# Rework of the dilated-attention score stage: PSUM placement of the QK products, the bias tiles, and the bias-add evacuation in both attention loops

A Trainium2 kernel in Tile, reviewed for correctness before it was run.

## The reference

~~~python
import math
import jax, jax.numpy as jnp
from jax import lax
import numpy as np
D_MODEL = 1024
BATCH = 1
SEQ = 512
DEPTH = 1
N_MEM = 256
MEM_HEADS = 4
MEM_HEAD_DIM = 128
MEM_WIDTH = MEM_HEADS * MEM_HEAD_DIM
D_RNN = 3 * D_MODEL // 4
LRU_BLOCK = 64
N_LRU_BLOCKS = D_RNN // LRU_BLOCK
CONV_WIDTH = 4
LRU_C = 8.0
DIL_GROUPS = ((128, 1), (512, 4), (2048, 16))
N_DIL_GROUPS = len(DIL_GROUPS)
HEADS_PER_GROUP = 4
DIL_HEAD_DIM = 64
N_DIL_HEADS = N_DIL_GROUPS * HEADS_PER_GROUP
DIL_QKV_WIDTH = 3 * N_DIL_HEADS * DIL_HEAD_DIM
DIL_OUT_WIDTH = HEADS_PER_GROUP * DIL_HEAD_DIM
NUM_BUCKETS = 32
MAX_DISTANCE = 2048
N_BRANCHES = 3
D_FF = 4 * D_MODEL
EPS = 1e-6
NEG = -1e30
SPLITS = (D_RNN, 2 * D_RNN, 2 * D_RNN + DIL_QKV_WIDTH, 2 * D_RNN + DIL_QKV_WIDTH + MEM_WIDTH)
D_IN = 2 * D_RNN + DIL_QKV_WIDTH + MEM_WIDTH + N_BRANCHES * D_MODEL
kernel_name = "hybrid_rglru_dilated_attn_memxattn_block"
def _rmsnorm(x, g):
    x32 = x.astype(jnp.float32)
    y = x32 * lax.rsqrt(jnp.mean(x32 * x32, axis=-1, keepdims=True) + EPS)
    return (y * g.astype(jnp.float32)).astype(x.dtype)
def _t5_bucket(dist):
    max_exact = NUM_BUCKETS // 2
    df = jnp.maximum(dist, 1).astype(jnp.float32)
    large = max_exact + (jnp.log(df / max_exact) / math.log(MAX_DISTANCE / max_exact)
                         * (NUM_BUCKETS - max_exact)).astype(jnp.int32)
    large = jnp.minimum(large, NUM_BUCKETS - 1)
    return jnp.where(dist < max_exact, dist, large)
def _rg_lru(xc, w_a, b_a, w_x, b_x, lam):
    B, S, C = xc.shape
    xb = xc.reshape(B, S, N_LRU_BLOCKS, LRU_BLOCK)
    r = jax.nn.sigmoid((jnp.einsum('bshi,hij->bshj', xb, w_a).reshape(B, S, C) + b_a).astype(jnp.float32))
    i = jax.nn.sigmoid((jnp.einsum('bshi,hij->bshj', xb, w_x).reshape(B, S, C) + b_x).astype(jnp.float32))
    log_a = -LRU_C * r * jax.nn.softplus(-lam.astype(jnp.float32))
    a = jnp.exp(log_a)
    mult = jnp.sqrt(-jnp.expm1(2.0 * log_a))
    b = mult * (i * xc.astype(jnp.float32))
    def combine(left, right):
        a1, b1 = left
        a2, b2 = right
        return a1 * a2, a2 * b1 + b2
    _, h = lax.associative_scan(combine, (a, b), axis=1)
    return h
def _dilated_group(q, k, v, table_g, dilation, span):
    B, S, H, Dh = q.shape
    L = S // dilation
    nb = -(-L // span)
    Lp = nb * span
    def to_blocks(t):
        t = t.reshape(B, L, dilation, H, Dh).transpose(0, 2, 3, 1, 4)
        t = jnp.pad(t, ((0, 0), (0, 0), (0, 0), (0, Lp - L), (0, 0)))
        return t.reshape(B, dilation, H, nb, span, Dh)
    def with_prev(t):
        prev = jnp.pad(t, ((0, 0), (0, 0), (0, 0), (1, 0), (0, 0), (0, 0)))[:, :, :, :-1]
        return jnp.concatenate([prev, t], axis=-2)
    qb = to_blocks(q)
    kk = with_prev(to_blocks(k))
    vv = with_prev(to_blocks(v))
    qi = jnp.arange(span)[:, None]
    kj = jnp.arange(2 * span)[None, :]
    off = qi + span - kj
    valid = (off >= 0) & (off <= span)
    mask = valid[None] & ((jnp.arange(nb)[:, None, None] > 0) | (kj >= span)[None])
    bucket = _t5_bucket(jnp.maximum(off, 0) * dilation)
    bias = jnp.transpose(table_g.astype(jnp.float32)[bucket], (2, 0, 1))
    s = jnp.einsum('brhnqc,brhnkc->brhnqk', qb, kk) * (DIL_HEAD_DIM ** -0.5) + bias[None, None, :, None]
    s = jnp.where(mask[None, None, None], s, NEG)
    m = jnp.max(s, axis=-1, keepdims=True)
    p = jnp.exp(s - m)
    den = jnp.sum(p, axis=-1)
    o = jnp.einsum('brhnqk,brhnkc->brhnqc', p, vv) / den[..., None]
    lse = m[..., 0] + jnp.log(den)
    o = o.reshape(B, dilation, H, Lp, Dh)[:, :, :, :L].transpose(0, 3, 1, 2, 4).reshape(B, S, H, Dh)
    lse = lse.reshape(B, dilation, H, Lp)[:, :, :, :L].transpose(0, 3, 1, 2).reshape(B, S, H)
    return o, lse
def setup_inputs(seed: int = 0) -> dict:
    key = jax.random.key(seed)
    ks = jax.random.split(key, 24)
    f32 = jnp.float32
    def nrm(k, shape, fan_in):
        return jax.random.normal(k, shape, f32) * (fan_in ** -0.5)
    def gain(k, n):
        return 1.0 + 0.05 * jax.random.normal(k, (n,), f32)
    u = jax.random.uniform(ks[11], (D_RNN,), f32, 0.9, 0.999)
    sig = u ** (1.0 / LRU_C)
    lam = jnp.log(sig) - jnp.log1p(-sig)
    return {
        "x": jax.random.normal(ks[0], (BATCH, SEQ, D_MODEL), f32),
        "mem": jax.random.normal(ks[1], (BATCH, N_MEM, D_MODEL), f32),
        "g_mix": gain(ks[2], D_MODEL),
        "w_in": nrm(ks[3], (D_MODEL, D_IN), D_MODEL),
        "b_gate": 0.01 * jax.random.normal(ks[4], (N_BRANCHES * D_MODEL,), f32),
        "conv_w": nrm(ks[5], (CONV_WIDTH, D_RNN), CONV_WIDTH),
        "conv_b": 0.01 * jax.random.normal(ks[6], (D_RNN,), f32),
        "w_rg_a": nrm(ks[7], (N_LRU_BLOCKS, LRU_BLOCK, LRU_BLOCK), LRU_BLOCK),
        "b_rg_a": 0.01 * jax.random.normal(ks[8], (D_RNN,), f32),
        "w_rg_x": nrm(ks[9], (N_LRU_BLOCKS, LRU_BLOCK, LRU_BLOCK), LRU_BLOCK),
        "b_rg_x": 0.01 * jax.random.normal(ks[10], (D_RNN,), f32),
        "lru_lambda": lam,
        "w_lru_out": nrm(ks[12], (D_RNN, D_MODEL), D_RNN),
        "rel_bias": 0.1 * jax.random.normal(ks[13], (NUM_BUCKETS, N_DIL_HEADS), f32),
        "w_dil_out": nrm(ks[14], (DIL_OUT_WIDTH, D_MODEL), DIL_OUT_WIDTH),
        "g_mem": gain(ks[15], D_MODEL),
        "w_mem_kv": nrm(ks[16], (D_MODEL, 2 * MEM_WIDTH), D_MODEL),
        "w_mem_out": nrm(ks[17], (MEM_WIDTH, D_MODEL), MEM_WIDTH),
        "w_out": nrm(ks[18], (D_MODEL, D_MODEL), D_MODEL),
        "g_mlp": gain(ks[19], D_MODEL),
        "w_mlp_in": nrm(ks[20], (D_MODEL, D_FF), D_MODEL),
        "w_mlp_out": nrm(ks[21], (D_FF, D_MODEL), D_FF),
        "g_final": gain(ks[22], D_MODEL),
    }
def reference(x, mem, g_mix, w_in, b_gate, conv_w, conv_b, w_rg_a, b_rg_a, w_rg_x, b_rg_x,
              lru_lambda, w_lru_out, rel_bias, w_dil_out, g_mem, w_mem_kv, w_mem_out, w_out,
              g_mlp, w_mlp_in, w_mlp_out, g_final):
    B, S, D = x.shape
    dt = x.dtype
    f32 = jnp.float32
    mem_n = _rmsnorm(mem, g_mem)
    for _ in range(DEPTH):
        h = _rmsnorm(x, g_mix)
        proj = h @ w_in
        x_lru, gate_lru, qkv, q_mem, gates = jnp.split(proj, SPLITS, axis=-1)
        xc = lax.conv_general_dilated(x_lru, conv_w[:, None, :].astype(x_lru.dtype), window_strides=(1,),
                                      padding=[(CONV_WIDTH - 1, 0)], dimension_numbers=('NWC', 'WIO', 'NWC'),
                                      feature_group_count=D_RNN) + conv_b
        hl = _rg_lru(xc, w_rg_a, b_rg_a, w_rg_x, b_rg_x, lru_lambda)
        y_lru = (jax.nn.gelu(gate_lru.astype(f32)) * hl).astype(dt) @ w_lru_out
        qkv = qkv.astype(f32).reshape(B, S, 3, N_DIL_GROUPS, HEADS_PER_GROUP, DIL_HEAD_DIM)
        outs, lses = [], []
        for g, (window, dil) in enumerate(DIL_GROUPS):
            o_g, lse_g = _dilated_group(qkv[:, :, 0, g], qkv[:, :, 1, g], qkv[:, :, 2, g],
                                        rel_bias[:, g * HEADS_PER_GROUP:(g + 1) * HEADS_PER_GROUP],
                                        dil, window // dil)
            outs.append(o_g)
            lses.append(lse_g)
        alpha = jax.nn.softmax(jnp.stack(lses, axis=0), axis=0)
        o_dil = jnp.sum(alpha[..., None] * jnp.stack(outs, axis=0), axis=0)
        y_dil = o_dil.reshape(B, S, DIL_OUT_WIDTH).astype(dt) @ w_dil_out
        kv = (mem_n @ w_mem_kv).astype(f32).reshape(B, N_MEM, 2, MEM_HEADS, MEM_HEAD_DIM)
        qm = q_mem.astype(f32).reshape(B, S, MEM_HEADS, MEM_HEAD_DIM)
        sm = jnp.einsum('bqhc,bkhc->bhqk', qm, kv[:, :, 0]) * (MEM_HEAD_DIM ** -0.5)
        pm = jax.nn.softmax(sm, axis=-1)
        om = jnp.einsum('bhqk,bkhc->bqhc', pm, kv[:, :, 1]).reshape(B, S, MEM_WIDTH)
        y_mem = om.astype(dt) @ w_mem_out
        gt = jax.nn.sigmoid((gates + b_gate).astype(f32)).reshape(B, S, N_BRANCHES, D)
        merged = (gt[:, :, 0] * y_lru.astype(f32) + gt[:, :, 1] * y_dil.astype(f32)
                  + gt[:, :, 2] * y_mem.astype(f32)).astype(dt)
        x = x + merged @ w_out
        hm = _rmsnorm(x, g_mlp)
        x = x + jnp.square(jax.nn.relu(hm @ w_mlp_in)) @ w_mlp_out
    return _rmsnorm(x, g_final)
_drawn_inputs = setup_inputs
def setup_inputs(seed=0):
    import zlib
    import numpy as np
    out = dict(_drawn_inputs(seed))
    spreads = {}
    factors = {'g_mix': 2.949,
     'b_gate': 23.781,
     'conv_b': 3.254,
     'b_rg_a': 64.0,
     'b_rg_x': 57.903,
     'rel_bias': 6.605,
     'g_mem': 8.0,
     'g_mlp': 4.768}
    for name, (base, spread) in spreads.items():
        noise = np.random.default_rng([zlib.crc32(name.encode()), seed]).standard_normal(out[name].shape)
        drawn = base * np.exp(spread * noise) if base else spread * noise
        out[name] = __import__('jax').numpy.asarray(drawn.astype(out[name].dtype))
    for name, factor in factors.items():
        out[name] = (out[name] * factor).astype(out[name].dtype)
    return out
~~~

## The kernel before

This version failed with a data race:

~~~text
PsumBankConflict: PSUM bank conflict (core 0): PE WRITE(ps_1167) and the earlier PE WRITE(ps_1167) both use PSUM bank 2, partitions 0-31, and nothing orders them: the earlier instruction is PE instruction #553 and engine PE is only synchronized with PE instructions through #432. PSUM collision: two Tensor Engine matmuls from different row tiles (stationary operands at SBUF partitions 0 and 64, tiling mode 64x128) write the same PSUM bank quadrant (partitions 0-127 and 0-127) without ordering. The PE array runs different row tiles of one tiling mode concurrently; on trn2 this is NRT error 1004 (PSUM_COLLISION) at 4 or more fp32 columns per matmul and silently wrong sums at 1-2 columns. Order the two with a semaphore wait, or put them on different banks. (neuron-cc's scheduler fences such pairs, in a pass concourse does not run; Tile serializes the accesses to each PSUM bank.)
Prior Instruction I-1168 :  PE Matmult wait:S[Activation_49]>=97 out=[dt.float32@ps_1167_set+128:[[512, 128], [1, 128]]] in=[dt.float32@k_1019_set:[[512, 64], [1, 128]], dt.float32@q_955_set:[[512, 64], [1, 128]]] start_tensor_calc=True stop_tensor_calc=True tile_size=(64, 128) tile_position=(0, 0) 
Current Instruction I-1169 :  PE Matmult out=[dt.float32@ps_1167_set+384:[[512, 128], [1, 128]]] in=[dt.float32@k_1019_set+32768:[[512, 64], [1, 128]], dt.float32@q_955_set+32768:[[512, 64], [1, 128]]] start_tensor_calc=True stop_tensor_calc=True tile_size=(64, 128) tile_position=(64, 0)  update:S[PE_49]+=2
~~~

~~~python
import math
from contextlib import ExitStack
import numpy as np
import concourse.bass as bass
import concourse.tile as tile
from concourse import mybir
from concourse._compat import with_exitstack
from concourse.masks import make_identity
F32 = mybir.dt.float32
F32R = mybir.dt.float32r
AF = mybir.ActivationFunctionType
ALU = mybir.AluOpType
AX = mybir.AxisListType
P = 128
S = 512
D = 1024
KT = D // P
NT = S // P
D_RNN = 768
NC_LRU = D_RNN // P
D_FF = 4096
N_MEM = 256
HPG = 4
HD = 64
EPS = 1e-6
NEG = -1e30
O_LRU = 0
O_GELU = D_RNN
O_Q = 2 * D_RNN
O_K = O_Q + 768
O_V = O_K + 768
O_QM = O_V + 768
O_G = O_QM + 512
NUM_BUCKETS = 32
MAX_DISTANCE = 2048
def _bucket(dist):
    max_exact = NUM_BUCKETS // 2
    df = np.maximum(dist, 1).astype(np.float32)
    large = max_exact + (np.log(df / np.float32(max_exact)) / np.float32(math.log(MAX_DISTANCE / max_exact))
                         * np.float32(NUM_BUCKETS - max_exact)).astype(np.int32)
    large = np.minimum(large, NUM_BUCKETS - 1)
    return np.where(dist < max_exact, dist, large)
def _bucket_onehots():
    oh = np.zeros((NUM_BUCKETS + 1, 3, 384), np.float32)
    m = np.arange(384)
    for g in range(3):
        if g == 0:
            off = 255 - m
            valid = (off >= 0) & (off <= 128)
            dist = off
        elif g == 1:
            off = 127 - m
            valid = off >= 0
            dist = 4 * off
        else:
            off = 127 - m
            valid = (off >= 0) & (off % 4 == 0)
            dist = 4 * off
        b = _bucket(np.maximum(dist, 0))
        for j in m:
            oh[b[j] if valid[j] else NUM_BUCKETS, g, j] = 1.0
    return oh
def _head_select():
    s = np.zeros((HPG, 2, P), np.float32)
    for hp in range(2):
        for p in range(P):
            s[2 * hp + p // HD, hp, p] = 1.0
    return s
@with_exitstack
def hybrid_block(ctx: ExitStack, tc: tile.TileContext, x, mem, g_mix, w_in, b_gate, conv_w, conv_b,
                 w_rg_a, b_rg_a, w_rg_x, b_rg_x, lru_lambda, w_lru_out, rel_bias, w_dil_out, g_mem,
                 w_mem_kv, w_mem_out, w_out, g_mlp, w_mlp_in, w_mlp_out, g_final, onehot, headsel, out):
    nc = tc.nc
    V, A, PE, G = nc.vector, nc.scalar, nc.tensor, nc.gpsimd
    cst = ctx.enter_context(tc.tile_pool(name="cst", bufs=1))
    big = ctx.enter_context(tc.tile_pool(name="big", bufs=1))
    wp = ctx.enter_context(tc.tile_pool(name="wp", bufs=1))
    sm = ctx.enter_context(tc.tile_pool(name="sm", bufs=1))
    pp = ctx.enter_context(tc.tile_pool(name="pp", bufs=8, space=bass.MemoryType.PSUM))
    dp = ctx.enter_context(tc.tile_pool(name="dp", bufs=1, space=bass.MemoryType.DRAM))
    def psum():
        return pp.tile([P, 512], F32, name="ps", tag="ps")
    def f(t):
        return t.bitcast(F32)
    def split_w(src, n1, n2):
        hi = wp.tile([P, n1, n2], F32R, name="whi", tag="whi", bufs=5)
        A.activation(hi, src, AF.Copy)
        lo = wp.tile([P, n1, n2], F32R, name="wlo", tag="wlo", bufs=5)
        V.tensor_sub(lo, src, f(hi))
        return hi, lo
    def raw_tile(n1, n2):
        return wp.tile([P, n1, n2], F32, name="raw", tag="raw", bufs=2)
    def cols(w, c0, n, k0=0, nk=None):
        nk = (w.shape[0] // P) if nk is None else nk
        return w[k0 * P:(k0 + nk) * P, c0:c0 + n].rearrange("(k p) n -> p k n", p=P)
    def slab(parts):
        raw = raw_tile(KT, 256)
        if parts[0][0] is parts[1][0] and parts[0][1] + P == parts[1][1]:
            nc.sync.dma_start(raw, cols(parts[0][0], parts[0][1], 256))
        else:
            for i, (w, c0) in enumerate(parts):
                nc.sync.dma_start(raw[:, :, i * P:(i + 1) * P], cols(w, c0, P))
        return [split_w(raw[:, :, i * P:(i + 1) * P], KT, P) for i in range(len(parts))]
    def mm3(ps, w, act, nk, k0=0, first=True, last=True):
        whi, wlo = w
        for k in range(nk):
            ah, al = act(k)
            PE.matmul(ps, whi[:, k0 + k, :], ah, start=first and k == 0, stop=False)
            PE.matmul(ps, whi[:, k0 + k, :], al, start=False, stop=False)
            PE.matmul(ps, wlo[:, k0 + k, :], ah, start=False, stop=last and k == nk - 1)
    ident = cst.tile([P, P], F32, name="ident")
    make_identity(nc, ident)
    nhalf = cst.tile([P, 1], F32, name="nhalf")
    V.memset(nhalf, -0.5)
    hT = (big.tile([P, KT, S], F32R, name="hT_hi", tag="hT_hi"),
          big.tile([P, KT, S], F32R, name="hT_lo", tag="hT_lo"))
    def rstd_of(xt, sq, tag):
        ss = sm.tile([P, 1], F32, name="ss", tag="ss" + tag, bufs=2)
        A.activation(sq, xt, AF.Square, accum_out=ss)
        ms = sm.tile([P, 1], F32, name="ms", tag="ms" + tag, bufs=2)
        V.tensor_scalar(ms, ss, 1.0 / D, EPS, op0=ALU.mult, op1=ALU.add)
        rs = sm.tile([P, 1], F32, name="rs", tag="rs" + tag, bufs=2)
        G.tensor_tensor(rs, ms, nhalf, op=ALU.pow)
        return rs
    def norm_T(xt, hn, gb, dst, t, tag):
        rs = rstd_of(xt, hn, tag)
        V.scalar_tensor_tensor(hn, xt, rs, gb, op0=ALU.mult, op1=ALU.mult)
        for half in range(2):
            ps = psum()
            for k in range(4):
                c = half * 4 + k
                PE.transpose(ps[:, k * P:(k + 1) * P], hn[:, c * P:(c + 1) * P], ident)
            pv = ps.rearrange("p (k n) -> p k n", k=4)
            hv = dst[0][:, half * 4:half * 4 + 4, t * P:(t + 1) * P]
            A.activation(hv, pv, AF.Copy)
            V.tensor_sub(dst[1][:, half * 4:half * 4 + 4, t * P:(t + 1) * P], pv, f(hv))
    def bcast(dst, g):
        G.dma_start(dst, bass.AP(tensor=g.tensor, offset=g.offset, ap=[[0, P], [1, D]]))
    xr = x.rearrange("o (t p) d -> p (o t) d", p=P)
    with tc.tile_pool(name="start", bufs=1) as st:
        gb = st.tile([P, D], F32, name="gb")
        xs = []
        for t in range(NT):
            xt = st.tile([P, D], F32, name=f"x{t}")
            (A if t % 2 else nc.sync).dma_start(xt, xr[:, t])
            xs.append(xt)
        bcast(gb, g_mix)
        for t in range(NT):
            hn = st.tile([P, D], F32, name="hn", bufs=2)
            norm_T(xs[t], hn, gb, hT, t, "x")
        vrow = st.tile([72, P], F32, name="vrow")
        G.dma_start(vrow[0:24], conv_w.rearrange("j (c p) -> (j c) p", p=P))
        for r0, v in ((24, conv_b), (30, b_rg_a), (36, b_rg_x), (42, lru_lambda), (48, b_gate)):
            n = v.shape[0] // P
            G.dma_start(vrow[r0:r0 + n], v.rearrange("(c p) -> c p", p=P))
        vec = cst.tile([P, 72], F32, name="vec")
        ps = psum()
        PE.transpose(ps[:, 0:72], vrow, ident[:72, :72])
        V.tensor_copy(vec, ps[:, 0:72])
        vh = cst.tile([P, 72], F32, name="vh")
        V.tensor_scalar(vh, vec, 0.5, None, op0=ALU.mult)
    def hmov(k):
        return hT[0][:, k, :], hT[1][:, k, :]
    sp2 = cst.tile([P, NC_LRU], F32, name="sp2")
    lam = vec[:, 42:48]
    def tiny(name):
        return sm.tile([P, NC_LRU], F32, name=name)
    ng, ab, ee, zz, z2, acc = (tiny(n) for n in ("ng", "ab", "ee", "zz", "z2", "acc"))
    V.tensor_scalar(ng, lam, -1.0, None, op0=ALU.mult)
    V.tensor_tensor(ab, ng, lam, op=ALU.max)
    A.activation(ee, ab, AF.Exp, scale=-1.0)
    V.tensor_scalar(zz, ee, 2.0, None, op0=ALU.add)
    V.reciprocal(zz, zz)
    V.tensor_mul(zz, zz, ee)
    V.tensor_mul(z2, zz, zz)
    V.tensor_scalar(acc, z2, 1.0 / 17, 1.0 / 15, op0=ALU.mult, op1=ALU.add)
    for n in (13, 11, 9, 7, 5, 3, 1):
        V.tensor_mul(acc, acc, z2)
        V.tensor_scalar(acc, acc, 1.0 / n, None, op0=ALU.add)
    V.tensor_mul(acc, acc, zz)
    V.tensor_scalar(ng, ng, 0.0, 2.0, op0=ALU.max, op1=ALU.mult)
    V.scalar_tensor_tensor(sp2, acc, 4.0, ng, op0=ALU.mult, op1=ALU.add)
    ylru = []
    lru = ctx.enter_context(ExitStack())
    lp = lru.enter_context(tc.tile_pool(name="lru", bufs=1))
    rg_raw = raw_tile(2 * NC_LRU, P)
    V.memset(rg_raw, 0.0)
    for m, w in ((0, w_rg_a), (1, w_rg_x)):
        for e in range(2):
            wv = w.rearrange("(c e) i j -> e i c j", e=2)
            G.dma_start(rg_raw[e * HD:(e + 1) * HD, m * NC_LRU:(m + 1) * NC_LRU, e * HD:(e + 1) * HD], wv[e])
    rg_hi = lp.tile([P, 2 * NC_LRU, P], F32R, name="rg_hi")
    rg_lo = lp.tile([P, 2 * NC_LRU, P], F32R, name="rg_lo")
    A.activation(rg_hi, rg_raw, AF.Copy)
    V.tensor_sub(rg_lo, rg_raw, f(rg_hi))
    def t512(name, bufs=1, dt=F32):
        return lp.tile([P, S], dt, name=name, bufs=bufs)
    def lru_in(c):
        wx, wg = slab([(w_in, O_LRU + c * P), (w_in, O_GELU + c * P)])
        px = psum()
        mm3(px, wx, hmov, KT)
        xl = lp.tile([P, S + 3], F32, name="xl", bufs=1)
        V.memset(xl[:, 0:3], 0.0)
        A.activation(xl[:, 3:], px, AF.Copy)
        pg = psum()
        mm3(pg, wg, hmov, KT)
        gl = t512("gl", 2)
        A.activation(gl, pg, AF.Copy)
        u = t512("u")
        A.activation(u, gl, AF.Square)
        V.tensor_scalar(u, u, 0.044715, 1.0, op0=ALU.mult, op1=ALU.add)
        V.tensor_mul(u, u, gl)
        A.activation(u, u, AF.Tanh, scale=math.sqrt(2.0 / math.pi))
        V.scalar_tensor_tensor(gl, u, 1.0, gl, op0=ALU.add, op1=ALU.mult)
        xc = t512("xc", 2)
        V.tensor_scalar(xc, xl[:, 0:S], vec[:, c:c + 1], vec[:, 24 + c:25 + c], op0=ALU.mult, op1=ALU.add)
        for j in range(1, 4):
            V.scalar_tensor_tensor(xc, xl[:, j:j + S], vec[:, 6 * j + c:6 * j + c + 1], xc,
                                   op0=ALU.mult, op1=ALU.add)
        xh = t512("xh", 2, F32R)
        A.activation(xh, xc, AF.Copy)
        xlo = t512("xlo", 2, F32R)
        V.tensor_sub(xlo, xc, f(xh))
        return xc, xh, xlo, gl
    def lru_gate(c, xc, xh, xlo, gl):
        pr, pi = psum(), psum()
        for m, p_ in ((0, pr), (1, pi)):
            i = m * NC_LRU + c
            PE.matmul(p_, rg_hi[:, i, :], xh, start=True, stop=False)
            PE.matmul(p_, rg_hi[:, i, :], xlo, start=False, stop=False)
            PE.matmul(p_, rg_lo[:, i, :], xh, start=False, stop=True)
        tt = t512("tt", 2)
        A.activation(tt, pr, AF.Tanh, bias=vh[:, 30 + c:31 + c], scale=0.5)
        ti = t512("ti")
        A.activation(ti, pi, AF.Tanh, bias=vh[:, 36 + c:37 + c], scale=0.5)
        A.activation(tt, tt, AF.Tanh, bias=sp2[:, c:c + 1], scale=sp2[:, c:c + 1])
        V.scalar_tensor_tensor(xc, ti, 1.0, xc, op0=ALU.add, op1=ALU.mult)
        return tt, xc, gl
    def lru_scan(c, tt, bx, gl):
        rc = t512("rc", 1)
        V.tensor_scalar(rc, tt, 1.0, None, op0=ALU.add)
        V.reciprocal(rc, rc)
        sq = t512("sq", 1)
        A.activation(sq, tt, AF.Sqrt)
        V.scalar_tensor_tensor(tt, tt, 1.0, rc, op0=ALU.subtract, op1=ALU.mult, reverse0=True)
        V.tensor_mul(sq, sq, rc)
        V.tensor_mul(sq, sq, bx)
        V.tensor_tensor_scan(rc, tt, sq, 0.0, op0=ALU.mult, op1=ALU.add)
        V.scalar_tensor_tensor(gl, gl, 0.5, rc, op0=ALU.mult, op1=ALU.mult)
        y = big.tile([P, 2, S], F32R, name="y", tag="y4", bufs=6)
        yh, yl = y[:, 0, :], y[:, 1, :]
        A.activation(yh, gl, AF.Copy)
        V.tensor_sub(yl, gl, f(yh))
        ylru.append((yh, yl))
    pend = {}
    pend[0] = lru_in(0)
    for c in range(NC_LRU):
        if c + 1 < NC_LRU:
            pend[c + 1] = lru_in(c + 1)
        s_ = lru_gate(c, *pend.pop(c))
        lru_scan(c, *s_)
    def q2k(name):
        return big.tile([P, S], F32, name=name, tag="q", bufs=12)
    def qk_proj(g):
        res = {}
        for nm, o in (("q", O_Q), ("k", O_K)):
            ws = slab([(w_in, o + g * 256), (w_in, o + g * 256 + P)])
            res[nm] = []
            for w in ws:
                ps = psum()
                mm3(ps, w, hmov, KT)
                t_ = q2k(nm)
                sc = 0.125 if nm == "q" else 1.0
                if g == 0:
                    A.activation(t_, ps, AF.Copy, scale=sc)
                else:
                    A.activation(t_.rearrange("p (r i) -> p r i", r=4), ps.rearrange("p (i r) -> p r i", r=4),
                                 AF.Copy, scale=sc)
                res[nm].append(t_)
        return res["q"], res["k"]
    def v_proj(g):
        vt = big.tile([P, 4, 256], F32, name="vt", tag="V", bufs=3)
        raw = raw_tile(KT, 256)
        nc.sync.dma_start(raw, cols(w_in, O_V + g * 256, 256))
        ws = [split_w(raw[:, i * 4:(i + 1) * 4, :], 4, 256) for i in range(2)]
        for t in range(4):
            ps = psum()
            for k in range(KT):
                hi, lo = ws[k // 4]
                if g == 0:
                    sl = slice(t * P, (t + 1) * P)
                else:
                    sl = slice(t, S, 4)
                ah, al = hT[0][:, k, sl], hT[1][:, k, sl]
                PE.matmul(ps[:, 0:256], ah, hi[:, k % 4, :], start=k == 0, stop=False)
                PE.matmul(ps[:, 0:256], ah, lo[:, k % 4, :], start=False, stop=False)
                PE.matmul(ps[:, 0:256], al, hi[:, k % 4, :], start=False, stop=k == KT - 1)
            A.activation(vt[:, t, :], ps[:, 0:256], AF.Copy)
        return vt
    lru.close()
    with tc.tile_pool(name="att", bufs=1) as ap_:
        oh = ap_.tile([NUM_BUCKETS + 1, 3, 384], F32, name="oh", tag="pr", bufs=3)
        G.dma_start(oh, onehot)
        rb = cst.tile([NUM_BUCKETS + 1, 12], F32, name="rb")
        V.memset(rb, NEG)
        G.dma_start(rb[0:NUM_BUCKETS], rel_bias)
        hs = cst.tile([HPG, 2, P], F32, name="hs")
        G.dma_start(hs, headsel)
        bvec = ap_.tile([HPG, 3, 384], F32, name="bvec", tag="pr", bufs=3)
        for g in range(3):
            ps = psum()
            PE.matmul(ps[0:HPG, 0:384], rb[:, g * HPG:(g + 1) * HPG], oh[:, g, :], start=True, stop=True)
            V.tensor_copy(bvec[:, g, :], ps[0:HPG, 0:384])
        bd = dp.tile([HPG, 3, 384], F32, name="bd")
        G.dma_start(bd, bvec)
        bw = dp.tile([P, HPG * 3 * 384], F32, name="bw")
        G.dma_start(bw, bass.AP(tensor=bd.tensor, offset=bd.offset, ap=[[0, P], [1, HPG * 3 * 384]]))
        T = []
        for g, n in ((0, 256), (1, P), (2, P)):
            t_ = ap_.tile([P, HPG, n], F32, name=f"T{g}")
            G.dma_start(t_, bass.AP(tensor=bw.tensor, offset=bw.offset + g * 384 + 127,
                                    ap=[[HPG * 3 * 384 - 1, P], [3 * 384, HPG], [1, n]]))
            T.append(t_)
        def softmax_stats(sc, nb, mz, i):
            V.tensor_reduce(mz[:, 0, i, :], sc, axis=AX.X, op=ALU.max)
            nm = sm.tile([P, HPG], F32, name="nm", tag="nm", bufs=3)
            V.tensor_scalar(nm, mz[:, 0, i, :], -1.0, None, op0=ALU.mult)
            for h in range(HPG):
                A.activation(sc[:, h, :], sc[:, h, :], AF.Exp, bias=nm[:, h:h + 1],
                             accum_out=mz[:, 1, i, h:h + 1])
        def hrow(tl, h, sl):
            e = h % 2
            return tl[h // 2][e * HD:(e + 1) * HD, sl]
        def p_T(pt, groups):
            res = []
            for i, four in enumerate(groups):
                ps = psum()
                for j, s_ in enumerate(four):
                    PE.transpose(ps[:, j * P:(j + 1) * P], s_, ident)
                t_ = ap_.tile([P, 4, P], F32, name="pT", bufs=3)
                pv = ps.rearrange("p (j n) -> p j n", j=4)
                n = len(four)
                if i % 2:
                    V.tensor_copy(t_[:, :n], pv[:, :n])
                else:
                    A.activation(t_[:, :n], pv[:, :n], AF.Copy)
                res.append(t_)
            return res
        def stats_T(mz, permute):
            st_ = ap_.tile([HPG, 2, S], F32, name="stT", bufs=2)
            for w in range(2):
                ps = psum()
                for i in range(4):
                    PE.transpose(ps[0:HPG, i * P:(i + 1) * P], mz[:, w, i, :], ident)
                if permute:
                    V.tensor_copy(st_[:, w].rearrange("p (i r) -> p r i", r=4),
                                  ps[0:HPG].rearrange("p (r i) -> p r i", r=4))
                else:
                    V.tensor_copy(st_[:, w], ps[0:HPG])
            return st_
        q0, k0 = qk_proj(0)
        v0 = v_proj(0)
        mzA = ap_.tile([P, 2, 4, HPG], F32, name="mzA")
        PA = []
        oA = [psum(), psum()]
        for b in range(4):
            pr = ap_.tile([P, HPG, 256], F32, name="pr", bufs=3)
            j0 = 0 if b else P
            for hp in range(2):
                ps = psum()
                pv = ps.rearrange("p (h n) -> p h n", h=2)
                for e in range(2):
                    h = 2 * hp + e
                    PE.matmul(pv[:, e, j0:], hrow(q0, h, slice(b * P, (b + 1) * P)),
                              hrow(k0, h, slice((b - 1) * P + j0, (b + 1) * P)), start=True, stop=True)
                V.tensor_add(pr[:, 2 * hp:2 * hp + 2, j0:], pv[:, :, j0:], T[0][:, 2 * hp:2 * hp + 2, j0:])
            softmax_stats(pr[:, :, j0:], 256 - j0, mzA, b)
            halves = ((1,) if b == 0 else (0, 1))
            pts = p_T(pr, [[pr[:, h, hf * P:(hf + 1) * P] for h in range(HPG)] for hf in halves])
            for i, hf in enumerate(halves):
                for h in range(HPG):
                    PE.matmul(oA[h // 2][(h % 2) * HD:(h % 2 + 1) * HD, b * P:(b + 1) * P],
                              v0[:, b - 1 + hf, h * HD:(h + 1) * HD], pts[i][:, h, :],
                              start=i == 0, stop=i == len(halves) - 1)
        oAs = []
        for hp in range(2):
            t_ = ap_.tile([P, S], F32, name="oAs", bufs=2)
            A.activation(t_, oA[hp], AF.Copy)
            oAs.append(t_)
        sA = stats_T(mzA, False)
        q1, k1 = qk_proj(1)
        q2, k2 = qk_proj(2)
        v1 = v_proj(1)
        v2 = v_proj(2)
        mzB = ap_.tile([P, 2, 4, HPG], F32, name="mzB")
        oB = [psum(), psum()]
        for r in range(4):
            pr = ap_.tile([P, HPG, 2, P], F32, name="pr", tag="pr", bufs=3)
            sl = slice(r * P, (r + 1) * P)
            for g, (qq, kk) in enumerate(((q1, k1), (q2, k2))):
                ps = psum()
                for h in range(HPG):
                    PE.matmul(ps[:, h * P:(h + 1) * P], hrow(qq, h, sl), hrow(kk, h, sl), start=True, stop=True)
                V.tensor_add(pr[:, :, g, :], ps.rearrange("p (h n) -> p h n", h=HPG), T[1 + g])
            softmax_stats(pr.rearrange("p h g n -> p h (g n)"), 256, mzB, r)
            pts = p_T(pr, [[pr[:, h, g, :] for h in range(HPG)] for g in range(2)])
            for g, vv in enumerate((v1, v2)):
                for h in range(HPG):
                    PE.matmul(oB[h // 2][(h % 2) * HD:(h % 2 + 1) * HD, sl],
                              vv[:, r, h * HD:(h + 1) * HD], pts[g][:, h, :], start=g == 0, stop=g == 1)
        oBs = []
        for hp in range(2):
            t_ = ap_.tile([P, S], F32, name="oBs", bufs=2)
            A.activation(t_.rearrange("p (i r) -> p r i", r=4), oB[hp].rearrange("p (r i) -> p r i", r=4), AF.Copy)
            oBs.append(t_)
        sB = stats_T(mzB, True)
        M = ap_.tile([HPG, S], F32, name="M")
        V.tensor_tensor(M, sA[:, 0], sB[:, 0], op=ALU.max)
        for s_ in (sA, sB):
            V.tensor_sub(s_[:, 0], s_[:, 0], M)
            A.activation(s_[:, 0], s_[:, 0], AF.Exp)
            V.tensor_mul(s_[:, 1], s_[:, 1], s_[:, 0])
        V.tensor_add(M, sA[:, 1], sB[:, 1])
        V.reciprocal(M, M)
        odil = []
        for s_ in (sA, sB):
            V.tensor_mul(s_[:, 0], s_[:, 0], M)
        for hp in range(2):
            for s_, o_ in ((sA, oAs[hp]), (sB, oBs[hp])):
                ps = psum()
                PE.matmul(ps, hs[:, hp, :], s_[:, 0, :], start=True, stop=True)
                V.tensor_mul(o_, o_, ps)
            V.tensor_add(oAs[hp], oAs[hp], oBs[hp])
            oh_ = big.tile([P, S], F32R, name="odh", tag="q", bufs=12)
            A.activation(oh_, oAs[hp], AF.Copy)
            ol_ = big.tile([P, S], F32R, name="odl", tag="q", bufs=12)
            V.tensor_sub(ol_, oAs[hp], f(oh_))
            odil.append((oh_, ol_))
    omem = []
    with tc.tile_pool(name="mem", bufs=1) as mp:
        gb = mp.tile([P, D], F32, name="gbm")
        bcast(gb, g_mem)
        mT = (mp.tile([P, KT, N_MEM], F32R, name="mT_hi"), mp.tile([P, KT, N_MEM], F32R, name="mT_lo"))
        mr = mem.rearrange("o (t p) d -> p (o t) d", p=P)
        for t in range(2):
            mt = mp.tile([P, D], F32, name="mt", bufs=1)
            G.dma_start(mt, mr[:, t])
            hn = mp.tile([P, D], F32, name="hnm", bufs=1)
            norm_T(mt, hn, gb, mT, t, "m")
        qm = []
        for s_ in range(2):
            for w in slab([(w_in, O_QM + s_ * 256), (w_in, O_QM + s_ * 256 + P)]):
                ps = psum()
                mm3(ps, w, hmov, KT)
                t_ = mp.tile([P, S], F32, name="qm", bufs=4)
                A.activation(t_, ps, AF.Copy)
                qm.append(t_)
        km = []
        for s_ in range(2):
            for w in slab([(w_mem_kv, s_ * 256), (w_mem_kv, s_ * 256 + P)]):
                ps = psum()
                mm3(ps[:, 0:N_MEM], w, lambda k: (mT[0][:, k, :], mT[1][:, k, :]), KT)
                t_ = mp.tile([P, N_MEM], F32, name="km", bufs=4)
                V.tensor_copy(t_, ps[:, 0:N_MEM])
                km.append(t_)
        vps = [psum(), psum()]
        for kh in range(2):
            raw = raw_tile(4, 512)
            nc.sync.dma_start(raw, cols(w_mem_kv, 512, 512, kh * 4, 4))
            for kk in range(2):
                hi, lo = split_w(raw[:, kk * 2:kk * 2 + 2, :], 2, 512)
                for j in range(2):
                    k = kh * 4 + kk * 2 + j
                    for mc in range(2):
                        ah, al = (mT[i][:, k, mc * P:(mc + 1) * P] for i in range(2))
                        PE.matmul(vps[mc], ah, hi[:, j, :], start=k == 0, stop=False)
                        PE.matmul(vps[mc], ah, lo[:, j, :], start=False, stop=False)
                        PE.matmul(vps[mc], al, hi[:, j, :], start=False, stop=k == KT - 1)
        vm = []
        for mc in range(2):
            t_ = mp.tile([P, 512], F32, name="vm", bufs=2)
            A.activation(t_, vps[mc], AF.Copy)
            vm.append(t_)
        scale = 1.0 / math.sqrt(128.0)
        for h in range(4):
            pT = [mp.tile([P, S], F32, name="pTm", bufs=2) for _ in range(2)]
            pps = [psum(), psum()]
            for t in range(NT):
                ps = psum()
                PE.matmul(ps[:, 0:N_MEM], qm[h][:, t * P:(t + 1) * P], km[h], start=True, stop=True)
                mx = sm.tile([P, 1], F32, name="mx", bufs=3)
                V.tensor_reduce(mx, ps[:, 0:N_MEM], axis=AX.X, op=ALU.max)
                V.tensor_scalar(mx, mx, -scale, None, op0=ALU.mult)
                pr = mp.tile([P, N_MEM], F32, name="prm", bufs=2)
                zz_ = sm.tile([P, 1], F32, name="zm", bufs=3)
                A.activation(pr, ps[:, 0:N_MEM], AF.Exp, bias=mx, scale=scale, accum_out=zz_)
                V.reciprocal(zz_, zz_)
                V.tensor_scalar(pr, pr, zz_, None, op0=ALU.mult)
                for mc in range(2):
                    PE.transpose(pps[mc][:, t * P:(t + 1) * P], pr[:, mc * P:(mc + 1) * P], ident)
            for mc in range(2):
                if mc:
                    V.tensor_copy(pT[mc], pps[mc])
                else:
                    A.activation(pT[mc], pps[mc], AF.Copy)
            ps = psum()
            for mc in range(2):
                PE.matmul(ps, vm[mc][:, h * P:(h + 1) * P], pT[mc], start=mc == 0, stop=mc == 1)
            oh_ = big.tile([P, S], F32R, name="omh", tag="q", bufs=12)
            A.activation(oh_, ps, AF.Copy)
            ol_ = big.tile([P, S], F32R, name="oml", tag="q", bufs=12)
            V.tensor_sub(ol_, ps, f(oh_))
            omem.append((oh_, ol_))
    ep = ctx.enter_context(tc.tile_pool(name="ep", bufs=1))
    def act_tile(name):
        return ep.tile([P, S], F32R, name=name, tag="act", bufs=20)
    def tmp(name, bufs=1):
        return ep.tile([P, S], F32, name=name, bufs=bufs)
    branches = (ylru, odil, omem)
    merged = []
    for c2 in range(KT // 2):
        gw = [slab([(w_in, O_G + b * D + c2 * 256), (w_in, O_G + b * D + c2 * 256 + P)]) for b in range(3)]
        raw = raw_tile(KT, 256)
        nc.sync.dma_start(raw[:, 0:6], cols(w_lru_out, c2 * 256, 256))
        nc.sync.dma_start(raw[:, 6:8], cols(w_dil_out, c2 * 256, 256))
        raw2 = raw_tile(4, 256)
        nc.sync.dma_start(raw2, cols(w_mem_out, c2 * 256, 256))
        for e in range(2):
            c = 2 * c2 + e
            pgs = []
            for b in range(3):
                ps = psum()
                mm3(ps, gw[b][e], hmov, KT)
                pgs.append(ps)
            wa = split_w(raw[:, :, e * P:(e + 1) * P], KT, P)
            wm = split_w(raw2[:, :, e * P:(e + 1) * P], 4, P)
            m = tmp("m", 1)
            for b, (w, k0, n) in enumerate(((wa, 0, 6), (wa, 6, 2), (wm, 0, 4))):
                ps = psum()
                mm3(ps, w, lambda k: branches[b][k], n, k0=k0)
                tg = tmp("tg", 2)
                A.activation(tg, pgs[b], AF.Tanh, bias=vh[:, 48 + 8 * b + c:49 + 8 * b + c], scale=0.5)
                if b == 0:
                    V.scalar_tensor_tensor(m, tg, 1.0, ps, op0=ALU.add, op1=ALU.mult)
                else:
                    V.scalar_tensor_tensor(tg, tg, 1.0, ps, op0=ALU.add, op1=ALU.mult)
                    V.tensor_add(m, m, tg)
            mh = act_tile("mh")
            A.activation(mh, m, AF.Copy, scale=0.5)
            ml = act_tile("ml")
            V.scalar_tensor_tensor(ml, m, 0.5, f(mh), op0=ALU.mult, op1=ALU.subtract)
            merged.append((mh, ml))
    x2 = {}
    gbm = big.tile([P, D], F32, name="gbmlp", tag="V", bufs=3)
    bcast(gbm, g_mlp)
    for nh in range(2):
        ws = []
        for kh in range(2):
            raw = raw_tile(4, 512)
            nc.sync.dma_start(raw, cols(w_out, nh * 512, 512, kh * 4, 4))
            ws += [split_w(raw[:, kk * 2:kk * 2 + 2, :], 2, 512) for kk in range(2)]
        acc_ = [psum() for _ in range(NT)]
        def step(t, k):
            hi, lo = ws[k // 2]
            mh, ml = merged[k]
            sl = slice(t * P, (t + 1) * P)
            PE.matmul(acc_[t], mh[:, sl], hi[:, k % 2, :], start=k == 0, stop=False)
            PE.matmul(acc_[t], mh[:, sl], lo[:, k % 2, :], start=False, stop=False)
            PE.matmul(acc_[t], ml[:, sl], hi[:, k % 2, :], start=False, stop=k == KT - 1)
        for a_ in range(4 * KT):
            if nh == 0:
                step(a_ % 4, a_ // 4)
            else:
                step(a_ // KT, a_ % KT)
        for t in range(NT):
            if nh == 0:
                x2[t] = big.tile([P, D], F32, name="x2", tag="y4", bufs=6)
                G.dma_start(x2[t], xr[:, t])
            V.tensor_add(x2[t][:, nh * 512:(nh + 1) * 512], x2[t][:, nh * 512:(nh + 1) * 512], acc_[t])
    hmT = (big.tile([P, KT, S], F32R, name="hmT_hi", tag="hT_hi"),
           big.tile([P, KT, S], F32R, name="hmT_lo", tag="hT_lo"))
    for t in range(NT):
        hn = big.tile([P, D], F32, name="hnx", tag="V", bufs=3)
        norm_T(x2[t], hn, gbm, hmT, t, "h")
    def hmmov(k):
        return hmT[0][:, k, :], hmT[1][:, k, :]
    def mlp_in(q):
        act = []
        for s_ in range(4):
            c0 = q * 1024 + s_ * 256
            for w in slab([(w_mlp_in, c0), (w_mlp_in, c0 + P)]):
                ps = psum()
                mm3(ps, w, hmmov, KT)
                r = tmp("m", 1)
                A.activation(r, ps, AF.Relu)
                i = len(act)
                if i < 3:
                    ah = big.tile([P, S], F32R, name="ah", tag="q", bufs=12)
                    al = big.tile([P, S], F32R, name="al", tag="q", bufs=12)
                else:
                    ah, al = act_tile("ah"), act_tile("al")
                A.activation(ah, r, AF.Square)
                s2 = tmp("tg", 2)
                V.tensor_mul(s2, r, r)
                V.tensor_sub(al, s2, f(ah))
                act.append((ah, al))
        return act
    gbf = big.tile([P, D], F32, name="gbf", tag="V", bufs=3)
    bcast(gbf, g_final)
    outr = out.rearrange("o (t p) d -> p (o t) d", p=P)
    def mlp_out(q, act):
        for nh in range(2):
            ws = []
            for kh in range(2):
                raw = raw_tile(4, 512)
                nc.sync.dma_start(raw, cols(w_mlp_out, nh * 512, 512, q * 8 + kh * 4, 4))
                ws += [split_w(raw[:, kk * 2:kk * 2 + 2, :], 2, 512) for kk in range(2)]
            acc_ = [psum() for _ in range(NT)]
            def step(t, k):
                hi, lo = ws[k // 2]
                ah, al = act[k]
                sl = slice(t * P, (t + 1) * P)
                PE.matmul(acc_[t], ah[:, sl], hi[:, k % 2, :], start=k == 0, stop=False)
                PE.matmul(acc_[t], ah[:, sl], lo[:, k % 2, :], start=False, stop=False)
                PE.matmul(acc_[t], al[:, sl], hi[:, k % 2, :], start=False, stop=k == KT - 1)
            last = q == 3 and nh == 1
            for a_ in range(4 * KT):
                if last:
                    step(a_ // KT, a_ % KT)
                else:
                    step(a_ % 4, a_ // 4)
            for t in range(NT):
                V.tensor_add(x2[t][:, nh * 512:(nh + 1) * 512], x2[t][:, nh * 512:(nh + 1) * 512], acc_[t])
                if last:
                    hn = big.tile([P, D], F32, name="hnx", tag="V", bufs=3)
                    rs = rstd_of(x2[t], hn, "f")
                    V.scalar_tensor_tensor(hn, x2[t], rs, gbf, op0=ALU.mult, op1=ALU.mult)
                    nc.sync.dma_start(outr[:, t], hn)
    acts = {0: mlp_in(0)}
    for q in range(4):
        if q + 1 < 4:
            acts[q + 1] = mlp_in(q + 1)
        mlp_out(q, acts.pop(q))
_INS = ["x", "mem", "g_mix", "w_in", "b_gate", "conv_w", "conv_b", "w_rg_a", "b_rg_a", "w_rg_x", "b_rg_x",
        "lru_lambda", "w_lru_out", "rel_bias", "w_dil_out", "g_mem", "w_mem_kv", "w_mem_out", "w_out",
        "g_mlp", "w_mlp_in", "w_mlp_out", "g_final"]
_OUTS = [((1, 512, 1024), "float32")]
def kernel(**inputs):
    import concourse.bacc as _bacc
    from concourse.bass_utils import run_bass_kernel_spmd as _run
    nc = _bacc.Bacc("TRN2", target_bir_lowering=False, num_devices=1)
    arrays, args = {}, []
    consts = {"onehot": _bucket_onehots(), "headsel": _head_select()}
    for name in _INS + list(consts):
        a = np.ascontiguousarray(consts[name] if name in consts else inputs[name])
        arrays[f"in_{name}_dram"] = a
        args.append(nc.dram_tensor(f"in_{name}_dram", a.shape, mybir.dt.from_np(a.dtype), kind="ExternalInput").ap())
    for i, (shape, dtype) in enumerate(_OUTS):
        dt = mybir.dt.from_np(np.dtype(dtype))
        args.append(nc.dram_tensor(f"out_{i}_dram", shape, dt, kind="ExternalOutput").ap())
    with tile.TileContext(nc) as tc:
        hybrid_block(tc, *args)
    r = _run(nc, [arrays], core_ids=[0])
    return r.results[0]["out_0_dram"]
~~~

## The change

The QK matmuls of even and odd heads contract over 64 rows that sit at SBUF partitions 0-63 and 64-127, so they run as different row tiles of the PE array. The change gives each head parity its own PSUM bank in both the local-window loop and the dilated loop, so a bank only ever receives one row tile. The bias-add then evacuates one parity at a time into every second head of `pr`. The biases of groups 1 and 2 are merged into one tile, `T12`, so that a single add covers both groups.

~~~diff
--- before.py
+++ after.py
@@ -314,14 +314,13 @@
         bd = dp.tile([HPG, 3, 384], F32, name="bd")
         G.dma_start(bd, bvec)
         bw = dp.tile([P, HPG * 3 * 384], F32, name="bw")
         G.dma_start(bw, bass.AP(tensor=bd.tensor, offset=bd.offset, ap=[[0, P], [1, HPG * 3 * 384]]))
-        T = []
-        for g, n in ((0, 256), (1, P), (2, P)):
-            t_ = ap_.tile([P, HPG, n], F32, name=f"T{g}")
+        T0 = ap_.tile([P, HPG, 256], F32, name="T0")
+        T12 = ap_.tile([P, HPG, 2, P], F32, name="T12")
+        for g, n, t_ in ((0, 256, T0), (1, P, T12[:, :, 0, :]), (2, P, T12[:, :, 1, :])):
             G.dma_start(t_, bass.AP(tensor=bw.tensor, offset=bw.offset + g * 384 + 127,
                                     ap=[[HPG * 3 * 384 - 1, P], [3 * 384, HPG], [1, n]]))
-            T.append(t_)
         def softmax_stats(sc, nb, mz, i):
             V.tensor_reduce(mz[:, 0, i, :], sc, axis=AX.X, op=ALU.max)
             nm = sm.tile([P, HPG], F32, name="nm", tag="nm", bufs=3)
             V.tensor_scalar(nm, mz[:, 0, i, :], -1.0, None, op0=ALU.mult)
@@ -365,16 +364,14 @@
         oA = [psum(), psum()]
         for b in range(4):
             pr = ap_.tile([P, HPG, 256], F32, name="pr", bufs=3)
             j0 = 0 if b else P
-            for hp in range(2):
-                ps = psum()
-                pv = ps.rearrange("p (h n) -> p h n", h=2)
-                for e in range(2):
-                    h = 2 * hp + e
-                    PE.matmul(pv[:, e, j0:], hrow(q0, h, slice(b * P, (b + 1) * P)),
-                              hrow(k0, h, slice((b - 1) * P + j0, (b + 1) * P)), start=True, stop=True)
-                V.tensor_add(pr[:, 2 * hp:2 * hp + 2, j0:], pv[:, :, j0:], T[0][:, 2 * hp:2 * hp + 2, j0:])
+            pvs = [psum().rearrange("p (h n) -> p h n", h=2) for _ in range(2)]
+            for h in range(HPG):
+                PE.matmul(pvs[h % 2][:, h // 2, j0:], hrow(q0, h, slice(b * P, (b + 1) * P)),
+                          hrow(k0, h, slice((b - 1) * P + j0, (b + 1) * P)), start=True, stop=True)
+            for e in range(2):
+                V.tensor_add(pr[:, e::2, j0:], pvs[e][:, :, j0:], T0[:, e::2, j0:])
             softmax_stats(pr[:, :, j0:], 256 - j0, mzA, b)
             halves = ((1,) if b == 0 else (0, 1))
             pts = p_T(pr, [[pr[:, h, hf * P:(hf + 1) * P] for h in range(HPG)] for hf in halves])
             for i, hf in enumerate(halves):
@@ -396,13 +393,14 @@
         oB = [psum(), psum()]
         for r in range(4):
             pr = ap_.tile([P, HPG, 2, P], F32, name="pr", tag="pr", bufs=3)
             sl = slice(r * P, (r + 1) * P)
+            pvs = [psum().rearrange("p (h g n) -> p h g n", h=2, g=2) for _ in range(2)]
             for g, (qq, kk) in enumerate(((q1, k1), (q2, k2))):
-                ps = psum()
                 for h in range(HPG):
-                    PE.matmul(ps[:, h * P:(h + 1) * P], hrow(qq, h, sl), hrow(kk, h, sl), start=True, stop=True)
-                V.tensor_add(pr[:, :, g, :], ps.rearrange("p (h n) -> p h n", h=HPG), T[1 + g])
+                    PE.matmul(pvs[h % 2][:, h // 2, g, :], hrow(qq, h, sl), hrow(kk, h, sl), start=True, stop=True)
+            for e in range(2):
+                V.tensor_add(pr[:, e::2], pvs[e], T12[:, e::2])
             softmax_stats(pr.rearrange("p h g n -> p h (g n)"), 256, mzB, r)
             pts = p_T(pr, [[pr[:, h, g, :] for h in range(HPG)] for g in range(2)])
             for g, vv in enumerate((v1, v2)):
                 for h in range(HPG):
~~~

## The check

The check is the build for the chip, then a run in the instruction-level simulator with its race detector on. The run must end, and the outputs must be finite and agree with the reference within bounds. The ways it can end:

A. it passes
B. a data race: two accesses to the same memory (SBUF, PSUM or DRAM) that nothing orders, a PSUM bank conflict among them
C. a semaphore race: a wait that different increments can meet, or an increment or clear that is not ordered with a wait and can change what the wait sees
D. deadlock or hang: instructions wait on each other for ever, whether the build finds the cycle, the simulator stops, or the run times out
E. NaN or inf turns up in an output or on the way
F. wrong values: finite, but they differ from the reference by more than the check allows
G. a read of memory that was never written or still holds another tile's data, or an access out of bounds
H. the build refuses the kernel: no space, an operand or instruction that the hardware rules do not allow, or a check of the builder such as low-precision accumulation
I. the chip stops the program with an error

## The review, before the run

**Row tiles per PSUM bank (the earlier fault).** `hrow` puts head h at partitions `(h % 2) * 64`, so the row tile is fixed by parity.
- In the first loop the target is `pvs[h % 2][:, h // 2, j0:]`. Heads 0 and 2 go to bank 0 from row 0, and heads 1 and 3 go to bank 1 from row 64.
- In the second loop the target is `pvs[h % 2][:, h // 2, g, :]`. Each bank gets four matmuls, all from one row tile, at columns 0, 256, 128 and 384.

No bank sees two row tiles before it is evacuated. When a slot is recycled, the next first write waits for the `V.tensor_add` that read it, and that add waited for the PE.

**Other sub-array matmuls.**
- The PV products into `oA` and `oB` use 128 rows and 64 columns. They differ only in column tile, on disjoint partitions, which the Trainium skill's PSUM page allows in one bank.
- The `rb` matmul (K=33) and the `hs` matmul (K=4) start at partition 0, one per bank.
- Everything else contracts over the whole partition range or is a single transpose per bank.

**Accumulate bits.** Each QK matmul has `start=True, stop=True` on its own columns. A later start in the bank clears bits, not data. In `oA[0]`, heads 0 and 1 have groups open together, but in quadrants 0-1 and 2-3. The PSUM page gives the zero region as bank × written quadrants, so `start=i == 0` on head 1 does not disturb head 0. The next column block starts only after both halves of the previous one.

**PSUM slots.** At the peak of one trip there are two `pvs`, two `p_T` banks and two `oA` or `oB` banks, six of `bufs=8`. `oA` and `oB` take slots only at their first PV write. The `pvs` banks need only the bias add to be freed, so no cycle forms.

**Head order and shapes.**
- `pvs[e][:, 0]` is head e and `pvs[e][:, 1]` is head e+2. That is what `pr[:, e::2, ...]`, `T0[:, e::2, ...]` and `T12[:, e::2]` select.
- The second add is [128, 2, 2, 128] on all three operands: three free dimensions, with one input from PSUM.
- Stepped slices already occur in `slice(t, S, 4)`, and open-ended ones in `xl[:, 3:]`.

**Bias tiles.** Row p, column n of a bias tile is entry `127 - p + n`.
- For group 0 the offset is 128 + p − n; for the others it is p − n. Both match the reference. The largest index is 382, below 384.
- `T12[:, :, 0, :]` is group 1, and `enumerate` gives g=0 to `(q1, k1)`, so the pairing agrees.
- The two DMAs interleave without sharing bytes, as the two-part `slab` loads already do. The add reads both halves and so depends on both DMAs.
- SBUF use is unchanged: `T12` is 4 KiB per partition, against two tiles of 2 KiB.

**Uninitialised data.** For b=0, `j0` is 128. Only `pr[:, :, 128:]` is written, and `halves = (1,)` reads only that. `mzA` and `mzB` are filled for all four trips before `stats_T`.

**Numerics.** Merging groups by log-sum-exp equals one softmax over their joined scores, so sharing a maximum for groups 1 and 2 is right. Group 2 in residue-mod-4 layout needs `off % 4 == 0` and distance `4 * off`, as coded. Masked scores near −1e30 exponentiate to 0, and every row keeps its diagonal.

**Later, unchanged code.**
- Memory attention, gates, merge and MLP were traced for layout and are consistent.
- V and A reads of one bank are chained by data: `ol_` needs `oh_`, and the Exp needs `mx`.
- The `q` tag peaks at 12 of 12 and `act` at 20 of 20.
- The six gate splits exceed `bufs=5` for `whi`, but the sixth copy waits only for a PE matmul that is already ready.

**Least trusted place.** The PV accumulation `start=i == 0` with two heads open in one bank relies on quadrant-wise clearing. Next comes the hand-built `bass.AP` on `bw`, where the ordering depends on tracking through `bw.tensor`. Neither is altered by this change.

Chances: A 85%, B 5%, C 1%, D 2%, E 1%, F 3%, G 1%, H 1%, I 1%.

Forecast: A

## The result

The version passed the check.

## Why

**The row tiles.** The earlier run decides what had to change. Its message shows two matmuls from stationary operands at partitions 0 and 64 writing one bank, at columns 128 and 384. Those columns fit the old line `PE.matmul(pv[:, e, j0:], ...` at b = 0. There `j0` is 128, so e = 0 lands at 128 and e = 1 at 256 + 128 = 384. The two heads had disjoint columns, but they shared a bank across two row tiles with nothing ordering them.

The new index is `pvs[h % 2][:, h // 2, j0:]`. `hrow` takes its rows from `e = h % 2`, so bank and row tile follow the same parity. Heads 0 and 2 go to one bank from partition 0. Heads 1 and 3 go to the other from partition 64. The old loop over `hp` in effect chose the bank with `h // 2`, which put heads 0 and 1 in one bank.

**The second loop.** The old code there wrote heads 0 to 3 into one `ps`, alternating row tiles, so by reading it had the same fault. The run stopped earlier, so that was not shown. `pvs[h % 2][:, h // 2, g, :]` repairs it too: each bank gets four matmuls of one parity, at columns 0, 128, 256 and 384.

**Reuse of a bank.** Each score bank is read only by its `V.tensor_add`. A later tile of tag "ps" takes that slot only after the add, and the add waits for the matmuls that filled the bank. The peak in a trip is two score banks, two from `p_T` and two of `oA` or `oB`, six of eight.

**Head order.** Bank e holds head e in its first half and head e + 2 in its second. `pr[:, e::2, j0:]` and `T0[:, e::2, j0:]` select the same two heads. Keeping the old slice form, `2 * hp:2 * hp + 2`, with `e` in place of `hp`, would have put head 2's scores in head 1's place and the reverse. The values would have been finite and wrong (not run).

**The merged bias.** `T12[:, :, 0, :]` receives group 1 and `T12[:, :, 1, :]` group 2. The score loop's g is 0 for `(q1, k1)` and 1 for `(q2, k2)`. The tile has the axis order of `pr`, so `V.tensor_add(pr[:, e::2], pvs[e], T12[:, e::2])` matches element by element. It depends on both bias DMAs. Swapping the two halves would have given each group the other's bias (not run).

**First trip.** At b = 0 only columns 128 to 255 of `pr` are written. The softmax takes `pr[:, :, j0:]` and `halves` is `(1,)`, so nothing reads the unwritten half.

**What the evidence does not settle.** No run separates the bank change from the bias merge; the pass covers both together. It also does not show how far the output lies inside the bounds. The PV accumulation, with two heads open in one bank, was not varied.

## On a chip

The pass shows no timing or accuracy on silicon. By the Trainium skill's page "ScalarE: Activation LUTs", Exp and Sqrt on the chip are table approximations with set error budgets, and nothing shown tells whether the check's bounds hold with them. No chip run is shown.

## The review in hindsight

The forecast was right. The deciding step was "the row tile is fixed by parity", followed by writing out both targets: heads 0 and 2 against heads 1 and 3, then columns 0, 256, 128 and 384 in the second loop. That tested the repair against the exact condition in the tool message and in both loops, although the message came from one of them.

The second useful step was pairing `pvs[e][:, 0]` and `pvs[e][:, 1]` with heads e and e + 2. That closed the new risk the repair brought in, a silent swap of heads.

The place it trusted least, the start flags of the PV products, was unchanged code and held. No real flaw stands out.

## What to carry to other kernels

When matmuls contract over part of the partitions, note where each stationary operand starts and which PSUM bank it writes. Two row tiles of one tiling mode that write the same PSUM bank quadrant need an order between them, even if their columns are disjoint. After a repair that regroups outputs by bank, write down which head or block each half of the bank holds, and check every reader's slice against it. Look for the same pattern in sibling loops, because a run that stops at the first conflict does not reach them.
